# A change to a kernel

A Trainium2 kernel in raw Bass. Each change is traced through the code before it is run; then its result is given, and at the end why.

## The inputs

From the reference program:

~~~python
D_MODEL = 1024
BATCH = 1
SEQ = 512
DEPTH = 2
DEC_BATCH = 8
DEC_SEQ = 8
PAST_LEN = 1024
PAGE_SIZE = 128
HEAD_DIM = 64
GLA_HEADS = D_MODEL // 256
GLA_DV = 64
GLA_DK = 32
GLA_RANK = 16
GLA_TAU = 16.0
HGRN_HEADS = D_MODEL // 256
HGRN_DK = 64
HGRN_DV = 64
ATT_HEADS = D_MODEL // 128
DILATED_GROUPS = ((128, 1), (512, 4), (2048, 16))
WINDOW_MAX = 2048
ROT_DIM = HEAD_DIM // 4
ROPE_THETA = 500000.0
CHUNK = 64
D_FF = 2816
N_EXPERTS = 8
TOP_K = 2
D_FF_EXPERT = 1408
EPS = 1e-6
MIX_WIDTH = GLA_HEADS * GLA_DV + HGRN_HEADS * HGRN_DV + ATT_HEADS * HEAD_DIM
IN_SPLITS = (
    GLA_HEADS * GLA_DK,
    GLA_HEADS * GLA_DK,
    GLA_HEADS * GLA_DV,
    GLA_RANK,
    GLA_HEADS * GLA_DV,
    HGRN_HEADS * HGRN_DK,
    HGRN_HEADS * HGRN_DK,
    HGRN_HEADS * HGRN_DV,
    HGRN_HEADS * HGRN_DV,
    ATT_HEADS * HEAD_DIM,
    ATT_HEADS * HEAD_DIM,
    ATT_HEADS * HEAD_DIM,
)
N_IN = sum(IN_SPLITS)
N_DENSE = (DEPTH + 1) // 2
N_MOE = DEPTH // 2
~~~

The reference program's inputs, by name, type and shape:

~~~text
x_prompt: float32 [1, 512, 1024]
x_sample: float32 [8, 8, 1024]
state_gla: float32 [2, 8, 4, 32, 64]
state_hgrn: float32 [2, 8, 4, 64, 64]
cache_k_win: float32 [2, 8, 1024, 8, 64]
cache_v_win: float32 [2, 8, 1024, 8, 64]
norm_mix_g: float32 [2, 1024]
w_in: float32 [2, 1024, 3344]
gla_w_gate_up: float32 [2, 16, 128]
gla_b_gate: float32 [2, 128]
gla_norm_g: float32 [2, 64]
hgrn_lb_logits: float32 [2, 256]
hgrn_norm_g: float32 [2, 64]
attn_q_norm_g: float32 [2, 64]
attn_k_norm_g: float32 [2, 64]
w_out: float32 [2, 1024, 1024]
norm_ffn_g: float32 [2, 1024]
ffn_w_gate: float32 [1, 1024, 2816]
ffn_w_up: float32 [1, 1024, 2816]
ffn_w_down: float32 [1, 2816, 1024]
moe_w_router: float32 [1, 1024, 8]
moe_w_gate: float32 [1, 8, 1024, 1408]
moe_w_up: float32 [1, 8, 1024, 1408]
moe_w_down: float32 [1, 8, 1408, 1024]
~~~

## The kernel

This version passes the check below. Parts that the changes do not touch are left out, as marked.

~~~python
from contextlib import ExitStack
import numpy as np
import concourse.bass as bass
from concourse import mybir
F32 = mybir.dt.float32
F32R = mybir.dt.float32r
U32 = mybir.dt.uint32
ALU = mybir.AluOpType
ACT = mybir.ActivationFunctionType
AX = mybir.AxisListType
P = 128
D_MODEL, SEQ, DEPTH, NB, DEC, PAST = 1024, 512, 2, 8, 8, 1024
NS = NB * DEC
T = SEQ + NS
HALF = T // 2
KC = D_MODEL // P
TT = SEQ // P
# ... lines 18 to 23 left out
FE = 11
EXPERTS = (2, 8)
BLK = 16
NBLK = P // BLK
SUB = 4
R = 6
SLOT = FE * P
JOBS = [("lr", 0), ("bf", 0), ("bq", 1), ("aq", 0), ("bf", 1), ("gu", 0), ("bq", 0), ("ak", 0)]
# ... lines 32 to 41 left out
NJ = len(JOBS)
JOB_AT = {j: n for n, j in enumerate(JOBS)}
HAS_W = [k not in ("gu", "s", "r") for k, _ in JOBS]
HAS_ACT = [k in ("bf", "bq", "g", "c", "s") for k, _ in JOBS]
HAS_DVE = [k not in ("c", "bq", "g") for k, _ in JOBS]
# ... lines 47 to 58 stand in the diff
ITEMS = ([("eb", 0), ("kd", 0), ("qt", 0)] + [("kt", i) for i in range(1, NBLK)]
         + [("sj", 0), ("h8", 0), ("h4", 0)] + [("pj", j) for j in range(SUB)])
NI = len(ITEMS)
FIRST, REST = ITEMS[:2 + NBLK], ITEMS[2 + NBLK:]
EARLY = 5
# ... lines 64 to 87 left out
CT = 3
CT_HEADS = (4, 2, 2)
# ... lines 90 to 117 left out
    row = p % 32
# ... lines 119 to 158 left out
    for nh in (4, 2):
# ... lines 160 to 165 left out
def build(nc, d):
    ctx = ExitStack()
    with ctx:
        def sb(name, cols):
            return ctx.enter_context(nc.sbuf_tensor(name, [P, cols], F32))
        def sem(name):
            return ctx.enter_context(nc.semaphore(name))
        def tiles(ap, n):
            return ap.rearrange("p (n t) -> p n t", n=n)
        X = tiles(sb("residual", KC * T), KC)
        ring = tiles(sb("weight_ring", R * SLOT), R)
        C = sb("constants", NCONST)
        const = {n: C[:, o:o + w] for n, (o, w) in COFF.items()}
# ... lines 179 to 185 left out
        with ExitStack() as over:
            over.enter_context(nc.sbuf_tensor("below_proj_1", [P, (TT + 1) * D_MODEL + N_LIN], F32))
            Ph = tiles(over.enter_context(nc.sbuf_tensor("proj_in_hi", [P, KC * T], F32R)), KC)
            over.enter_context(nc.sbuf_tensor("below_proj_2", [P, 8 * T + N_PROJ], F32))
            Pl = tiles(over.enter_context(nc.sbuf_tensor("proj_in_lo", [P, KC * T], F32R)), KC)
            Uh, Ul = (tiles(over.enter_context(nc.sbuf_tensor(n, [P, 2 * 1024], F32R)), 2) for n in ("proj_weights_hi", "proj_weights_lo"))
        with ExitStack() as over:
            Hh, Hl = (tiles(over.enter_context(nc.sbuf_tensor(n, [P, KC * T], F32R)), KC) for n in ("ffn_in_hi", "ffn_in_lo"))
            hidh, hidl = (tiles(over.enter_context(nc.sbuf_tensor(n, [P, FE * T], F32R)), FE) for n in ("hidden_hi", "hidden_lo"))
            ft = tiles(over.enter_context(nc.sbuf_tensor("ffn_temps", [P, 4 * T], F32)), 4)
            Wh, Wl = (tiles(over.enter_context(nc.sbuf_tensor(n, [P, NSPLIT * SLOT], F32R)), NSPLIT) for n in ("weights_hi", "weights_lo"))
        with ExitStack() as over:
            over.enter_context(nc.sbuf_tensor("below_out_1", [P, (TT + 1) * D_MODEL], F32))
            Oh, Ol = (tiles(over.enter_context(nc.sbuf_tensor(n, [P, 2 * 1024], F32R)), 2) for n in ("out_weights_hi", "out_weights_lo"))
            over.enter_context(nc.sbuf_tensor("below_out_2", [P, N_LIN - 4096], F32))
            Ml, Mh = (tiles(over.enter_context(nc.sbuf_tensor(n, [P, KC * T], F32R)), KC) for n in ("mixed_lo", "mixed_hi"))
        with ExitStack() as over:
            over.enter_context(nc.sbuf_tensor("below_expert_1", [P, (TT + 1) * D_MODEL + N_LIN + KC * T + 64], F32))
            HTh, HTl = (tiles(over.enter_context(nc.sbuf_tensor(n, [P, FE * P], F32R)), FE) for n in ("hidden_turned_hi", "hidden_turned_lo"))
            over.enter_context(nc.sbuf_tensor("below_expert_2", [P, 8 * T - 64 - 2 * FE * P], F32))
            EWh, EWl = (tiles(over.enter_context(nc.sbuf_tensor(n, [P, NW * SLOT], F32R)), NW) for n in ("expert_weights_hi", "expert_weights_lo"))
            Xh, Xl = (tiles(over.enter_context(nc.sbuf_tensor(n, [P, KC * P], F32R)), KC) for n in ("item_in_hi", "item_in_lo"))
        V = tiles(sb("values", (TT + 1) * D_MODEL), TT + 1)
# ... lines 209 to 215 left out
        SCR = sb("scratch", N_SCR)
        def vec(L, name):
            o, w = VOFF[name]
            return VEC[:, L * NVEC + o:L * NVEC + o + w]
# ... lines 220 to 235 left out
        sq = tiles(SCR[:, 64:64 + 4 * T], 4)
        rinv = SCR[:, 5 * T:6 * T]
        (qe_, kdt_, kt_, qt, dring_, a_, kd, vbd, pring_) = carve(
            SCR, CT * T, (TT + 1) * P, (NBLK - 1) * SEQ, SEQ, 3 * T, 4 * T, T, 512, 2 * T)
        Qbd = [ring[:, i - 1, 1024:1024 + TT * 64] if i <= 5 else qt[:, (i - 6) * 256:(i - 5) * 256] for i in range(1, NBLK)]
# ... lines 241 to 243 left out
        Kt = kt_.rearrange("p (i c s) -> p i c s", i=NBLK - 1, c=TT)
        Dr = tiles(dring_, 3)
        A = tiles(a_, 4)
        Pr = tiles(pring_, 2)
        E_rows = Pr[:, 0, :]
        lent = [[(RING0[L] + U_IN + u) % R for u in range(2)] for L in range(DEPTH)]
        K4 = [[ring[:, lent[L][0], half * SEQ:half * SEQ + SEQ] for half in range(2)] for L in range(DEPTH)]
# ... lines 251 to 257 stand in the diff
        S0 = H[:, 4:8, :].rearrange("p a t -> p (a t)")[:, 768:768 + CT * NB * DV].rearrange(
# ... lines 259 to 267 left out
        PAIRS = 2
# ... lines 269 to 303 left out
        got, kept = ([qk_[:, o + 2 * st:o + 2 + 2 * st].bitcast(U32) for st in range(2)] for o in (40, 48))
# ... lines 305 to 313 stand in the diff
            return ps[:, 2 * k:2 * k + 2, 0:HALF]
# ... lines 315 to 321 stand in the diff
        stored_kv = sem("new_kv_out")
        lb_exp, lb_ready, eps_ready, kt_zero = (sem(n) for n in ("lb_exp", "lb_ready", "eps_ready", "kt_zeroed"))
        sq_ready, sq_added, sums_done, rinv_ready, h_ready = (sem(n) for n in (
# ... lines 325 to 330 stand in the diff
        lf_abs, lf_ready = sem("lf_abs"), sem("logf_ready")
# ... lines 332 to 335 left out
        kdt_ps, kdt_ready, a_ready, as_ready = (sem(n) for n in ("kdt_ps", "kdt_ready", "a_ready", "as_ready"))
        e_ready, at_done, ats_done = (sem(n) for n in (
            "in_block_rows", "in_block_spread", "in_block_spread_samples"))
        upd_done, s_ready, vbd_ready, vbd_used, supd_done, sn_ready = (sem(n) for n in (
# ... lines 340 to 351 left out
        pf_ready, phi_ready, uhi_ready, u_split = (sem(n) for n in (
# ... lines 353 to 373 left out
        def ud_ffn(L):
            return UD0[L] + NVU + U_OUT
        def pf_ffn(L):
# ... lines 377 to 385 stand in the diff
            return j if before is None else before * U_BODY + (U_FIRST + j)
# ... lines 387 to 403 left out
        for L in range(DEPTH):
# ... lines 405 to 426 left out
        def _(sp):
            for i in range(4):
                sp.dma_start(X[:, 2 * i:2 * i + 2, :], d["x"][:, 2 * i:2 * i + 2]).then_inc(x_in[i], 16)
            for dst, src in ((C[:, 0:P], d["consts"][:, 0:P]), (VEC[:, :], d["vecs"]), (LB[:, 16:20], d["lb_logits"]),
                             (WU[0:RANK, :], d["w_up"])):
                sp.dma_start(dst, src).then_inc(c_in, 16)
            def slot_for(n):
                if n >= R:
                    s, v = released[n - R]
                    sp.wait_ge(s, v)
                return n % R
            old_k, new_k = (d[x].rearrange("l b p h s -> (l b) p h s") for x in ("kcache", "ok_s"))
            old_v, new_v = (d[x].rearrange("l b p c e -> (l b) p c e") for x in ("vcache", "ov_s"))
            def shift(q, values):
                if values:
                    o, n_ = (x[bass.ds(q, 1)].rearrange("o p c e -> (o p) (c e)") for x in (old_v, new_v))
                    sp.dma_start(n_[0:P - 1], o[1:P]).then_inc(shifted, 16)
# ... lines 444 to 454 stand in the diff
                f = 0
                for kind, i in JOBS:
                    if kind in ("gu", "s", "r"):
# ... lines 458 to 474 stand in the diff
                        sp.wait_ge(sn_ready, CT * (L + 1))
# ... lines 476 to 480 left out
                    if part < 2:
                        src = d["kcache"][L, b][:, 2 * half:2 * half + 2]
                    else:
                        src = d["vcache"][L, b][:, 4 * half:4 * half + 4]
# ... lines 485 to 488 left out
                    else:
                        dst, src = (x.rearrange(form, a=2, b=2) for x, form in (
# ... lines 491 to 500 left out
                with sp.Fori(0, EXPERTS[L]) as e:
                    for j in range(U_EXP):
                        s = (base_ring + j) % R
                        sp.wait_ge(unit_done, e * U_EXP + (base_ud + j - R + 1))
                        if j < 2 * FE:
                            src = d["w_gu"][bass.ds(e * (2 * FE) + j, 1)].rearrange("o p c -> (o p) c")
# ... lines 507 to 511 left out
                        else:
                            src = d["w_dn"][bass.ds(e * KC + (j - 2 * FE), 1)].rearrange("o p c -> (o p) c")
# ... lines 514 to 537 left out
            for tt in range(TT + 1):
                rows = P if tt < TT else NS
                sp.wait_ge(xtok_ready, tt + 1)
                sp.dma_start(d["y"][tt * P:tt * P + rows], X_tok[0:rows, tt, :]).then_inc(y_first, 16)
            for tt in range(TT + 1):
                rows = P if tt < TT else NS
# ... lines 544 to 566 left out
        def _(pool):
            pool.wait_ge(rest_in, 16)
# ... lines 569 to 575 stand in the diff
                        op = nc.gpsimd.memset((K4[L][half], K8[L])[u], 0.0)
                op.then_inc(level_zero, 1)
                pool.wait_ge(pe_job, (L + 1) * NJ)
# ... lines 579 to 587 stand in the diff
                    Bb = B[:, ct, 0:SEQ].rearrange("p (n s) -> p n s", s=SUB)
                    for kind, i in items:
# ... lines 590 to 595 left out
                        if kind == "kt" and ct == 0:
                            nc.gpsimd.memset(Kt[:, i - 1, :, BLK * i:P], 0.0).then_inc(kt_zero, 1)
# ... lines 598 to 649 left out
                pool.dma_start(d["os_hgrn_p"][L], S[:, 1:3, 3, :]).then_inc(stored_s, 16)
# ... lines 651 to 656 stand in the diff
                    pool.dma_start(d["ov_s"][L, b][P - 1], V[DEC * b:DEC * b + DEC, TT, 512:1024]).then_inc(stored_kv, 16)
                pool.wait_ge(stored_kv, (L + 1) * 16 * (2 + 2 * NB))
                pool.wait_ge(stored_s, (L + 1) * 64)
                for n, k in enumerate(SPLIT_ORDER):
                    pool.wait_ge(mixhi_ready, 9 * L + n + 1)
                    w = T if k < 4 else SEQ
                    nc.gpsimd.tensor_tensor(Ml[:, k, 0:w], mix[:, k, 0:w], Mh[:, k, 0:w], ALU.subtract).then_inc(mixlo_ready, 1)
                pool.wait_ge(mixhi_ready, 9 * (L + 1))
                nc.gpsimd.tensor_tensor(Ml[:, 4:8, SEQ:T], mix[:, 4:8, SEQ:T], Mh[:, 4:8, SEQ:T], ALU.subtract).then_inc(mixlo_ready, 1)
                if L == 0:
                    for c in range(0, KC, 2):
                        pool.wait_ge(hhi_ready, c + 1)
                        nc.gpsimd.tensor_tensor(Hl[:, c, :], ft[:, c % 4, :], Hh[:, c, :], ALU.subtract).then_inc(h_ready, 2)
# ... lines 670 to 683 left out
            for tt in range(TT + 1):
                rows = P if tt < TT else NS
# ... lines 686 to 730 left out
        def _(act):
# ... lines 732 to 754 left out
            for L in range(DEPTH):
                def wait_mix(c, L=L):
                    if L == 0:
                        act.wait_ge(x_in[c // 2], 16)
                    else:
                        act.wait_ge(out_evac, pf_ffn(0) + KC + c + 1)
                def hi(u, L=L):
                    n = RING0[L] + u
                    if u >= 2:
                        act.wait_ge(*released[n - 2])
                    act.wait_ge(w_land[n % R], 16 * (n // R + 1))
                    nc.scalar.activation(Uh[:, u % 2, :], ring[:, n % R, 0:1024], ACT.Copy).then_inc(uhi_ready, 1)
                if L:
                    norm(2 * L, sq, rinv, wait_mix, 0, lambda: hi(0))
                else:
                    norm(2 * L, sq, rinv, wait_mix)
# ... lines 771 to 795 stand in the diff
# ... lines 796 to 802 left out
                    act.wait_ge(pe_job, L * NJ + n + 1)
                    src = pair((n + 1) % 4)
# ... lines 805 to 826 left out
                def exps(ct, items, L=L):
                    for kind, i in items:
                        n = L * CT * NI + ct * NI + ITEM_AT[(kind, i)]
                        D = Dr[:, n % 3, :]
                        if kind == "eb":
                            act.wait_ge(dve_job, (L + 1) * DVE_N[-1])
                            act.wait_ge(pe_job, (L + 1) * NJ)
                            if n >= 3:
                                act.wait_ge(term_ready, n - 2)
                            nc.scalar.activation(D, B[:, ct, :], ACT.Exp).then_inc(exp_ready, 1)
                            continue
                        act.wait_ge(diff_ready, (L * CT + ct) * (NI - 1) + ITEM_AT[(kind, i)])
                        if kind == "kd":
                            v = D
                        elif kind == "qt":
                            v = D[:, 0:SEQ].rearrange("p (c s) -> p c s", c=TT)[:, :, BLK:P]
                        elif kind == "kt":
                            v = D[:, 0:SEQ].rearrange("p (c s) -> p c s", c=TT)[:, :, 0:BLK * i]
                        elif kind == "pj":
                            v = D[:, 0:SEQ // SUB * (SUB - i)]
                        elif kind in ("h8", "h4"):
                            m = 8 if kind == "h8" else 4
                            halves = D[:, 0:SEQ].rearrange("p (n b s) -> p n b s", b=2, s=m)
                            nc.scalar.activation(halves[:, :, 0, :], halves[:, :, 0, :], ACT.Exp, scale=-1.0)
                            v = halves[:, :, 1, :]
                        else:
                            v = D[:, 0:SEQ]
                        nc.scalar.activation(v, v, ACT.Exp).then_inc(exp_ready, 1)
                def copy_kdt(ct, L=L):
                    act.wait_ge(kdt_ps, CT * L + ct + 1)
# ... lines 857 to 873 stand in the diff
# ... lines 874 to 968 left out
                def hi(e, j):
                    n, w = n0 + j, 1024 if j < 2 * FE else SLOT
                    act.wait_ge(w_land[n % R], e * (16 * U_EXP // R) + 16 * (n // R + 1))
                    if e or j >= NSPLIT:
                        act.wait_ge(unit_done, e * U_EXP + (ud_ffn(0) + j - NSPLIT + 1))
                    nc.scalar.activation(Wh[:, j % NSPLIT, 0:w], ring[:, n % R, 0:w], ACT.Copy).then_inc(whi_ready, 1)
# ... lines 975 to 1000 left out
            for tt in range(TT + 1):
                rows = P if tt < TT else NS
# ... lines 1003 to 1007 left out
            for tt in range(TT + 1):
                rows = P if tt < TT else NS
# ... lines 1010 to 1076 left out
        def _(pe):
# ... lines 1078 to 1085 left out
            def landed(n):
                pe.wait_ge(w_land[n % R], 16 * (n // R + 1))
                return ring[:, n % R, :]
# ... lines 1089 to 1095 stand in the diff
                    nc.tensor.matmul(ps[:, bank, col:col + P], const["ones"], const["ones"], start=True, stop=True, skip_group_check=True)
# ... lines 1097 to 1101 left out
            pe.wait_ge(c_in, 16 * 4)
            for L in range(DEPTH):
                if L:
                    pe.wait_ge(out_evac, pf_ffn(0) + EXPERTS[0] * KC)
# ... lines 1106 to 1140 stand in the diff
                            pe.wait_ge(act_job, L * ACT_N[-1] + ACT_N[m])
                        else:
                            pe.wait_ge(dve_job, L * DVE_N[-1] + DVE_N[m])
                    if HAS_W[n]:
# ... lines 1145 to 1153 left out
                    elif kind == "s":
                        pe.wait_ge(act_job, L * ACT_N[-1] + ACT_N[JOB_AT[("c", i)]])
                        op = gemm(out, const["bones"], e1s[:, i % 2, :], 0, 1)
                    else:
# ... lines 1158 to 1163 stand in the diff
                        nc.tensor.transpose(ps[:, 1, c * P:c * P + P], kd[:, c * P:c * P + P], const["ident"])
                    o = (ct > 0) * P
                    if ct:
# ... lines 1167 to 1176 stand in the diff
                    n_a = 8 * L + (0, 4, 6)[ct]
                    heads = [(h, chunk_rows(h, nh), ((0, 4, 6)[ct] + h) * DV) for h in range(nh)]
                    def off_blocks(n):
                        i, c = 1 + n // TT, n % TT
# ... lines 1181 to 1187 stand in the diff
                        for n in range(n_off):
# ... lines 1189 to 1198 stand in the diff
                        op = nc.tensor.matmul(ps[:, 1, 0:NS].rearrange("p (b t) -> p b t", b=NB), const["to_row"][:, BLK - 1 - j:BLK - 1 - j + P],
                                              sj[:, :, j, :], start=j == 0, stop=j == DEC - 1)
                    op.then_inc(prod_used, 1)
# ... lines 1202 to 1212 stand in the diff
                        pj = Pr[:, (j + 1) % 2, 0:SEQ // SUB * w].rearrange("p (n q s) -> p n q s", q=BLK // SUB, s=w)
                        for q in range(BLK // SUB):
                            row = q * SUB + j
                            op = nc.tensor.matmul(ps[:, 0, :].rearrange("p (n s) -> p n s", s=BLK)[:, :, row:row + w],
# ... lines 1217 to 1227 stand in the diff
                    q8 = Q8[L].rearrange("p (n s) -> p n s", s=8)
# ... lines 1229 to 1244 left out
                    def state_products(some):
                        for h, r, vo in some:
                            pe.wait_ge(vbd_ready, 8 * L + vo // DV + 1)
# ... lines 1248 to 1253 stand in the diff
                    if nh == 4:
                        pe.wait_ge(a_ready, n_a + 3)
                        idle_products(6, 3)
                        pe.wait_ge(s0_in[0], 16 * (L + 1))
                        pe.wait_ge(s0_in[1], 16 * (L + 1))
                    pe.wait_ge(a_ready, n_a + nh)
                    for k in range(nh // 2):
# ... lines 1261 to 1266 left out
                        pe.wait_ge(as_ready, CT * L + ct + 1)
# ... lines 1268 to 1275 left out
                        for b in range(NB):
                            t = DEC * b
                            for h, r, vo, o in both:
                                op = nc.tensor.matmul(ps[o, bs, t:t + DEC], S0[r, ct, b, :], Qe[r, ct, SEQ + t:SEQ + t + DEC],
                                                      start=False, stop=True, skip_group_check=True)
                        op.then_inc(o_done, 1)
                        if 2 * k + 2 < nh:
# ... lines 1283 to 1288 stand in the diff
                        nc.tensor.matmul(ps[:, OSS_BANK[k], :], const["bones"], osq, start=True, stop=True)
                    for k in range(nh // 2):
# ... lines 1291 to 1293 left out
                pe.wait_ge(sn_ready, CT * (L + 1))
# ... lines 1295 to 1487 left out
            for tt in range(TT + 1):
                rows = P if tt < TT else NS
# ... lines 1490 to 1495 left out
            nc.tensor.matmul(ps[:, 0, 0:40], const["before"], M, start=True, stop=True, skip_group_check=True)
# ... lines 1497 to 1583 left out
        def _(dve):
# ... lines 1585 to 1602 left out
            def lower_bound_inputs():
# ... lines 1604 to 1606 left out
                v.tensor_tensor(LB[:, 26:28], l1, LB[:, 28:30], ALU.subtract).then_inc(lb_ready, 1)
            def lower_bounds():
# ... lines 1609 to 1614 left out
                link(v.tensor_tensor(LB[:, 0:2], w0, w0, ALU.subtract))
                link(v.tensor_tensor(LB[:, 28:30], w0, w1, ALU.add))
                link(v.tensor_tensor(LB[:, 2:4], LB[:, 28:30], w0, ALU.subtract))
# ... lines 1618 to 1624 stand in the diff
                        add_square(0, sq, c)
                    dve.wait_ge(c_in, 16 * 4)
                    lower_bound_inputs()
# ... lines 1628 to 1643 stand in the diff
                        lo(1)
                if L == 0:
                    lower_bounds()
                v.memset(V[NS:P, TT, :], 0.0)
                for u in range(2, NV + 1):
# ... lines 1649 to 1655 stand in the diff
                        link(v.scalar_tensor_tensor(rtmp, B[:, 0, :], 0.0, rtmp, ALU.min, ALU.subtract))
# ... lines 1657 to 1663 left out
                    src = pair((n + 1) % 4)
                    s = n % 2
                    if kind in ("bf", "bq", "g", "s"):
                        dve.wait_ge(act_job, L * ACT_N[-1] + ACT_N[n])
# ... lines 1668 to 1671 left out
                    elif kind == "bf":
                        f, kk = e0[:, s, :], e1s[:, s, :]
# ... lines 1674 to 1697 left out
                def terms(ct, items, L=L):
                    nh = CT_HEADS[ct]
# ... lines 1700 to 1766 left out
                for ct in range(CT):
                    nh = CT_HEADS[ct]
                    terms(ct, REST[SOON:])
# ... lines 1770 to 1777 stand in the diff
                    n_at = 8 * L + (0, 4, 6)[ct]
                    for h in range(nh):
                        a3 = A[:, h, 0:SEQ].rearrange("p (c s) -> p c s", c=TT)
                        dve.wait_ge(at_done, n_at + h + 1)
# ... lines 1782 to 1788 stand in the diff
                    dve.wait_ge(upd_done, CT * L + ct + 1)
# ... lines 1790 to 1849 left out
                for c in range(NB + 2):
# ... lines 1851 to 1877 left out
                    if c >= NB:
# ... lines 1879 to 1883 left out
# ... lines 1884 to 1889 stand in the diff
                    v.tensor_tensor(split(X[:, m, :]), split(X[:, m, :]), pair(p % 4), ALU.add).then_inc(out_evac, 1)
# ... lines 1891 to 1897 left out
                def lo(e, j):
                    n, w = RING0[0] + U_IN + U_OUT + j, 1024 if j < 2 * FE else SLOT
                    dve.wait_ge(whi_ready, e * U_EXP + (j + 1))
                    v.tensor_tensor(Wl[:, j % NSPLIT, 0:w], ring[:, n % R, 0:w], Wh[:, j % NSPLIT, 0:w], ALU.subtract).then_inc(w_split, 1)
# ... lines 1902 to 2054 left out
def lay_inputs(i):
# ... lines 2056 to 2069 left out
    parts = [np.split(w_in[L], cuts, axis=1) for L in range(DEPTH)]
    feat, val = [], []
    for L in range(DEPTH):
        a_q, a_k, a_v, a_lr, a_g, b_q, b_f, b_i, b_g, c_q, c_k, c_v = parts[L]
        wide_lr = np.concatenate([a_lr, np.zeros((D_MODEL, P - RANK), a_lr.dtype)], 1)
        by_kind = {"lr": wide_lr, "bf": b_f, "aq": a_q, "ak": a_k, "bq": b_q, "g": np.concatenate([a_g, b_g], 1),
# ... lines 2076 to 2082 stand in the diff
    gates, ups, downs = [], [], []
    for h in range(2):
        gates.append(i["ffn_w_gate"][0][:, h * half:(h + 1) * half])
# ... lines 2086 to 2096 left out
    for L in range(DEPTH):
# ... lines 2098 to 2135 left out
~~~

## The check

Each version is built for the chip and then run in the instruction-level simulator with its race detector on. The run must end, and the outputs must be finite and agree with the reference within bounds. A version can fail by a data race, a semaphore race, a deadlock, NaN or inf, wrong values, a read of memory that it has not written, or a refusal by the build. The simulator fills memory that was never written with NaN and refuses most reads of bytes that still belong to an earlier tile. The race detector takes semaphore waits and drains, with what follows from them, as order. Queue order serves between TensorE's matmuls and transposes, except in the row-tile case below; on another engine it does not order a compute instruction's write after an earlier compute instruction's read, whatever the distance. It also counts as data races, when nothing orders them, two engines on one PSUM bank and 32-partition quadrant, reads included; two matmuls from different row tiles of one tiling mode into one bank and quadrant; and two Pool instructions in which different Q7 cores both read or both write the same 16 partitions, the cores being counted from each operand's start partition. A wait on an engine's compute instruction covers its earlier compute instructions. Most reads of SBUF or PSUM bytes last written under another tensor's name are refused, padding included.

## Change 1, to the kernel above

~~~diff
--- before.py
+++ after.py
@@ -47,12 +47,16 @@
 ACT_N = np.cumsum(HAS_ACT).tolist()
 DVE_N = np.cumsum(HAS_DVE).tolist()
 NFEAT = sum(HAS_W)
-NV = 8
-U_IN = NV + NFEAT
+NV = 4
+N_SPLIT_IN = NV + NFEAT
+U_IN = N_SPLIT_IN + NV
+LATE = 5
+N_VAL = TT + 1 + LATE
+LATE_TILE, LATE_BANK = (0, 1, 2, TT, 3), (3, 0, 3, 7, 6)
 U_OUT = KC
 U_EXP = 2 * FE + KC
 RING0 = [0, U_IN + U_OUT + EXPERTS[0] * U_EXP]
-NVU = NV - 2
+NVU = NV - 1
 UD0 = [0, NVU + U_OUT + EXPERTS[0] * U_EXP]
 UD_ITEMS = UD0[1] + NVU + U_OUT
 PF0 = [0, U_OUT + EXPERTS[0] * KC]
@@ -251,7 +255,6 @@
         K8, Q8, Q4 = ([ring[:, lent[L][1], a:e] for L in range(DEPTH)] for a, e in ((0, SEQ), (SEQ, SEQ + SEQ // 2), (SEQ + SEQ // 2, 2 * SEQ)))
         norm_at = [[(A[:, 2 * k, 0:SEQ], A[:, 2 * k + 1, 0:SEQ], Pr[:, k % 2, SEQ:T]) for k in ks] for ks in ((0, 1), (1,), (1,))]
         AT_BANK = ((1, 2, 3, 0), (3, 0), (3, 0))
-        ATS_AT = (0, 4 * P // 2, 4 * P // 2)
         OSS_BANK = (7, 0)
         KDS_BANK = (2, 4, 4)
         S = H[:, 4:8, :].rearrange("p a t -> p (a t)")[:, 0:CT * 4 * DV].rearrange("p (c k v) -> p c k v", c=CT, k=4)
@@ -305,9 +308,12 @@
         put = [qk_[:, 44 + 2 * st:46 + 2 * st].bitcast(U32) for st in range(2)]
         slot_w = [qk_[:, 45 + 2 * st:46 + 2 * st] for st in range(2)]
         PART = ((0, P), (1, CAP2))
+        x_kept = nc.dram_tensor("residual_kept", (P, KC, T), F32, kind="Internal").ap()
         xd = nc.dram_tensor("normed_rows", (T + CAP, D_MODEL), F32, kind="Internal").ap()
         tab = nc.dram_tensor("slot_table", ((MAX_ITEMS + 1) * CAP, 2), U32, kind="Internal").ap()
         ps = ctx.enter_context(nc.psum_tensor("ps", [P, 8, 512], F32))
+        ATS = [[ps[0:NS, 4 + h, 0:NS] for h in range(4)]] + [[ps[0:NS, 7, h * NS:h * NS + NS] for h in range(2)]] * 2
+        ATS_ALL = [ps[0:NS, 4:8, 0:NS]] + [ps[0:NS, 7, 0:2 * NS].rearrange("p (h s) -> p h s", h=2)] * 2
         def sq_slot(c):
             return 1 + (c - 1) % 3 if c else 0
         def pair(k):
@@ -315,7 +321,7 @@
         def split(ap):
             return ap.rearrange("p (a t) -> p a t", a=2)
         router_in = sem("router_in")
-        x_in, c_in, rest_in, w_land = [sem(f"x_or_paired_piece_in{i}") for i in range(PAIRS)] + [sem(f"x_in{i}") for i in range(PAIRS, 4)], sem("vectors_in"), sem("consts_in"), [sem(f"weights_in{i}") for i in range(R)]
+        x_in, c_in, rest_in, w_land = [sem(f"x_or_paired_piece_in{i}") for i in range(PAIRS)] + [sem(n) for n in ("x_in2_or_residual_kept", "x_in3_or_residual_back")], sem("vectors_in"), sem("consts_in"), [sem(f"weights_in{i}") for i in range(R)]
         s0_in = [sem("gla_state_in"), sem("hgrn_state_in")]
         piece_in = [sem(f"cache_piece_in{i}") for i in range(NPC - PAIRS)]
         stored_s, shifted = sem("states_out"), sem("caches_shifted")
@@ -325,6 +331,7 @@
             "sq_ready", "squares_added", "squares_or_logits_summed", "rinv_ready", "h_ready"))
         h_odd = sem("odd_h_lo_ready")
         v_ready, v_half = sem("v_ready"), sem("v_product")
+        x_spilled, x_back = x_in[2], x_in[3]
         unit_done, pe_job, act_job, dve_job = (sem(n) for n in ("unit_done", "pe_job", "act_job", "dve_job"))
         out_evac = sem("out_evac")
         dch, ach = sem("dve_chain"), sem("act_chain")
@@ -377,9 +384,9 @@
             return PF0[L] + U_OUT
         released = []
         for L in range(DEPTH):
-            for half in range(2):
-                released += [(unit_done, UD0[L] + 3 * half + u + 1) for u in range(3)] + [(v_half, 10 * L + 5 * half + 5)]
+            released += [(unit_done, UD0[L] + u + 1) for u in range(3)] + [(v_half, N_VAL * L + TT + 1)]
             released += [(pe_job, L * NJ + n + 1) for n in range(NJ) if HAS_W[n]]
+            released += [(v_half, N_VAL * (L + 1))] * NV
             released += [(unit_done, UD0[L] + NVU + OUT_ORDER.index(u) + 1) for u in range(U_OUT)]
             released += [(unit_done, UD0[L] + NVU + U_OUT + u + 1) for u in range(EXPERTS[0] * U_EXP if L == 0 else 0)]
         def item_unit(before, j):
@@ -444,11 +451,17 @@
                 else:
                     o, n_ = (x[bass.ds(q, 1)].rearrange("o p h s -> (o p) h s") for x in (old_k, new_k))
                     sp.dma_start(n_[:, :, 0:PAST - DEC], o[:, :, DEC:PAST]).then_inc(shifted, 16)
+            def keep_residual(u):
+                for c in range(3) if u == 0 else (u + 2,) if u < KC - 2 else ():
+                    sp.wait_ge(out_evac, pf_ffn(0) + KC + c + 1)
+                    sp.dma_start(x_kept[:, c], X[:, c, :]).then_inc(x_spilled, 16)
             for L in range(DEPTH):
                 n = RING0[L]
                 for u in range(NV):
                     s = slot_for(n)
                     sp.dma_start(ring[:, s, 0:1024], d["w_v"][L, u]).then_inc(w_land[s], 16)
+                    if L:
+                        keep_residual(u)
                     if L == 0 and u == 1:
                         sp.dma_start(C[:, P:], d["consts"][:, P:]).then_inc(rest_in, 16)
                     n += 1
@@ -458,17 +471,24 @@
                         continue
                     s = slot_for(n)
                     sp.dma_start(ring[:, s, 0:1024], d["w_feat"][L, f]).then_inc(w_land[s], 16)
+                    if L:
+                        keep_residual(NV + f)
                     f += 1
                     n += 1
                     if f % 3 == 0 and 1 <= f // 3 <= 6:
                         k = f // 3 - 1
                         shift((0, 13)[L] + k // 2, k % 2)
+                for u in range(NV):
+                    s = slot_for(n)
+                    sp.dma_start(ring[:, s, 0:1024], d["w_v"][L, NV + u]).then_inc(w_land[s], 16)
+                    n += 1
                 if L == 1:
                     sp.dma_start(tab.rearrange("(a b) c -> a (b c)", a=16), d["no_slots"]).then_inc(spare_in, 16)
                     sp.dma_start(xd[T:T + CAP], d["no_rows"]).then_inc(spare_in, 16)
                     sp.dma_start(d["y"][T:T + CAP], d["no_rows"]).then_inc(y_first, 16)
                 for u in range(2, R):
                     slot_for(n + u)
+                sp.dma_start(X, x_kept if L else d["x"]).then_inc(x_back, 16)
                 for at, (b, part) in enumerate(piece_order):
                     m, slot = cache_piece(L, b, part)
                     if at == PAIRS:
@@ -569,7 +589,7 @@
             for L in range(DEPTH):
                 for c in range(1, KC):
                     pool.wait_ge(phi_ready, L * KC + c + 1)
-                    nc.gpsimd.tensor_tensor(Pl[:, c, :], sq[:, c % 4, :], Ph[:, c, :], ALU.subtract).then_inc(h_ready, 1)
+                    nc.gpsimd.tensor_tensor(Pl[:, c, :], X[:, c, :], Ph[:, c, :], ALU.subtract).then_inc(h_ready, 1)
                 for u in range(2):
                     pool.wait_ge(*released[RING0[L] + U_IN + u - R])
                     for half in range(2 - u):
@@ -579,9 +599,8 @@
                 pool.dma_start(S0[:, 0, :, :], d["s0_gla"][L]).then_inc(s0_in[0], 16)
                 pool.dma_start(S0[:, 1:3, :, :], d["s0_hgrn"][L]).then_inc(s0_in[1], 16)
                 pool.wait_ge(dve_job, (L + 1) * DVE_N[-1])
-                pool.wait_ge(v_ready, 10 * (L + 1))
+                pool.wait_ge(v_ready, N_VAL * L + TT + 1)
                 pool.dma_start(d["ok_p"][L], QK[:, 4:8, 0:SEQ]).then_inc(stored_kv, 16)
-                pool.dma_start(d["ov_p"][L], V[:, 0:TT, 512:1024]).then_inc(stored_kv, 16)
                 def differences(ct, items, L=L):
                     Bp = B[:, ct, 0:SEQ].rearrange("p (c s) -> p c s", c=TT)
                     Bs = B[:, ct, SEQ:T].rearrange("p (b s) -> p b s", b=NB)
@@ -651,6 +670,8 @@
                 pool.wait_ge(sn_ready, CT * (L + 1))
                 pool.dma_start(d["os_gla_s"][L], S0[:, 0, :, :]).then_inc(stored_s, 16)
                 pool.dma_start(d["os_hgrn_s"][L], S0[:, 1:3, :, :]).then_inc(stored_s, 16)
+                pool.wait_ge(v_ready, N_VAL * (L + 1))
+                pool.dma_start(d["ov_p"][L], V[:, 0:TT, 512:1024]).then_inc(stored_kv, 16)
                 for b in range(NB):
                     s = SEQ + DEC * b
                     pool.dma_start(d["ok_s"][L, b][:, :, PAST - DEC:PAST], QK[:, 4:8, s:s + DEC]).then_inc(stored_kv, 16)
@@ -771,25 +792,30 @@
                     hi(0)
                 for c in range(KC):
                     act.wait_ge(pf_ready, L * KC + c + 1)
-                    nc.scalar.activation(Ph[:, c, :], sq[:, c % 4, :], ACT.Copy).then_inc(phi_ready, 1)
+                    nc.scalar.activation(Ph[:, c, :], X[:, c, :], ACT.Copy).then_inc(phi_ready, 1)
                     if c == 1:
                         hi(1)
                 if L == 0:
                     act.wait_ge(lb_ready, 1)
                     nc.scalar.activation(LB[:, 20:24], LB[:, 24:28], ACT.Exp).then_inc(lb_exp, 1)
-                for n in range(10):
-                    if n % 5 == 0:
-                        for u in ((2, 3, 4), (5, 6, 7, 8))[n // 5]:
-                            hi(u)
-                    act.wait_ge(v_half, 10 * L + n + 1)
-                    half, tt = n // 5, n % 5
+                for u in range(2, NV + 1):
+                    hi(u)
+                for tt in range(TT + 1):
+                    act.wait_ge(v_half, N_VAL * L + tt + 1)
                     rows = P if tt < TT else NS
-                    if L and n == 0:
+                    if L and tt == 0:
                         act.wait_ge(stored_kv, 16 * (2 + 2 * NB))
-                    nc.scalar.activation(V[0:rows, tt, half * 512:half * 512 + 512], ps[P - rows:P, n % 8, :],
-                                         ACT.Copy).then_inc(v_ready, 1)
+                    nc.scalar.activation(V[0:rows, tt, 0:512], ps[P - rows:P, tt, :], ACT.Copy).then_inc(v_ready, 1)
+                def late_values(n, L=L):
+                    act.wait_ge(v_half, N_VAL * L + TT + 2 + n)
+                    if n == 3:
+                        for h in range(2):
+                            op = nc.scalar.activation(V[0:NS, TT, 512 + 256 * h:768 + 256 * h], ps[NS * h:NS * h + NS, LATE_BANK[n], 0:256], ACT.Copy)
+                    else:
+                        op = nc.scalar.activation(V[:, LATE_TILE[n], 512:1024], ps[:, LATE_BANK[n], :], ACT.Copy)
+                    op.then_inc(v_ready, 1)
                 for n, (kind, i) in enumerate(JOBS):
-                    if HAS_W[n] and NV + sum(HAS_W[:n]) + 1 < U_IN:
+                    if HAS_W[n] and NV + sum(HAS_W[:n]) + 1 < N_SPLIT_IN:
                         hi(NV + sum(HAS_W[:n]) + 1)
                     if not HAS_ACT[n]:
                         continue
@@ -857,17 +883,25 @@
                     nc.scalar.activation(KdT[:, 0:TT, :], ps[:, 1, :].rearrange("p (c s) -> p c s", c=TT), ACT.Copy)
                     o = (ct > 0) * P
                     nc.scalar.activation(KdT[0:NS, TT, :], ps[0:NS, KDS_BANK[ct], o:o + P], ACT.Copy).then_inc(kdt_ready, 1)
-                exps(0, FIRST)
+                exps(0, FIRST[:EARLY])
+                late_values(0)
+                exps(0, FIRST[EARLY:])
+                late_values(1)
                 copy_kdt(0)
                 exps(0, REST[:SOON])
+                late_values(2)
                 for ct in range(CT):
                     exps(ct, REST[SOON:])
+                    if ct == 1:
+                        late_values(3)
                     if ct + 1 < CT:
                         exps(ct + 1, FIRST[:EARLY])
                     act.wait_ge(prod_used, (CT * L + ct + 1) * N_ROW)
                     nc.scalar.activation(E_rows, ps[:, 0:2, :].rearrange("p a t -> p (a t)")[:, 0:T], ACT.Copy).then_inc(e_ready, 1)
                     if ct + 1 < CT:
                         exps(ct + 1, FIRST[EARLY:])
+                    if ct == 1:
+                        late_values(4)
                     m0, np2 = (0, 2, 3)[ct], CT_HEADS[ct] // 2
                     for k in range(np2):
                         osq, _, osq_s = norm_at[ct][k]
@@ -1089,7 +1123,7 @@
             def split_unit(n, kn):
                 L = n >= RING0[1]
                 u = n - RING0[L]
-                pe.wait_ge(u_split, L * U_IN + u + 1)
+                pe.wait_ge(u_split, L * N_SPLIT_IN + u + 1)
                 return [x[:, u % 2, :].rearrange("p (k c) -> p k c", k=kn) for x in (Uh, Ul)]
             def idle_products(n, bank, col=0):
                 for _ in range(n):
@@ -1106,35 +1140,30 @@
                 norm(2 * L, sq)
                 idle_products(18, 7)
                 ring_n = RING0[L]
-                for half in range(2):
-                    for u in range(4):
-                        w = split_unit(ring_n, 2)
-                        ring_n += 1
-                        for kk in range(2):
-                            k = 2 * u + kk
-                            if half == 0:
-                                if k == 0:
-                                    pe.wait_ge(h_odd, 5 * L + 1)
-                                else:
-                                    pe.wait_ge(h_ready, L * (2 * KC - 1) + k)
-                            for tt in range(5):
-                                n = half * 5 + tt
-                                if k == 0 and n >= 8:
-                                    pe.wait_ge(v_ready, 10 * L + n - 7)
-                                t = tt * P if tt < TT else T - P
-                                h = [x[:, k, t:t + P] for x in (Ph, Pl)]
-                                for m, (x, y) in enumerate(((0, 0), (0, 1), (1, 0))):
-                                    op = nc.tensor.matmul(ps[:, n % 8, :], h[x], w[y][:, kk, :],
-                                                          start=k == 0 and m == 0, stop=k == KC - 1 and m == 2)
-                                if k == KC - 1:
-                                    op.then_inc(v_half, 1)
-                        if u < 3:
-                            op.then_inc(unit_done, 1)
+                for u in range(NV):
+                    w = split_unit(ring_n, 2)
+                    ring_n += 1
+                    for kk in range(2):
+                        k = 2 * u + kk
+                        if k == 0:
+                            pe.wait_ge(h_odd, 5 * L + 1)
+                        else:
+                            pe.wait_ge(h_ready, L * (2 * KC - 1) + k)
+                        for tt in range(TT + 1):
+                            t = tt * P if tt < TT else T - P
+                            h = [x[:, k, t:t + P] for x in (Ph, Pl)]
+                            for m, (x, y) in enumerate(((0, 0), (0, 1), (1, 0))):
+                                op = nc.tensor.matmul(ps[:, tt, :], h[x], w[y][:, kk, :],
+                                                      start=k == 0 and m == 0, stop=k == KC - 1 and m == 2)
+                            if k == KC - 1:
+                                op.then_inc(v_half, 1)
+                    if u < NV - 1:
+                        op.then_inc(unit_done, 1)
                 pe.wait_ge(rest_in, 16)
                 for n, (kind, i) in enumerate(JOBS):
                     out = pair((n + 1) % 4)
                     if n < 4:
-                        pe.wait_ge(v_ready, 10 * L + (4, 6, 8, 10)[n])
+                        pe.wait_ge(v_ready, N_VAL * L + (4, 5, 5, 5)[n])
                     else:
                         m = n - 4
                         if JOBS[m][0] in ("bf", "bq", "g", "c", "s"):
@@ -1158,6 +1187,20 @@
                         pe.wait_ge(dve_job, L * DVE_N[-1] + DVE_N[JOB_AT[("s", i)]])
                         op = gemm(out, const["rot"], QK[:, i, :], 0, 1)
                     op.then_inc(pe_job, 1)
+                late_w = [landed(ring_n + u) for u in range(NV)]
+                ring_n += NV
+                def late_values(n, ks):
+                    if LATE_TILE[n] < TT:
+                        parts = [(ps[:, LATE_BANK[n], :], LATE_TILE[n] * P, 0)]
+                    else:
+                        parts = [(ps[NS * h:NS * h + NS, LATE_BANK[n], 0:256], SEQ, 256 * h) for h in range(2)]
+                    for k in ks:
+                        for out, t, c in parts:
+                            w = out.shape[-1]
+                            op = nc.tensor.matmul(out, X[:, k, t:t + out.shape[0]], late_w[k // 2][:, k % 2 * 512 + c:k % 2 * 512 + c + w],
+                                                  start=k == 0, stop=k == KC - 1, skip_group_check=True)
+                    if KC - 1 in ks:
+                        op.then_inc(v_half, 1)
                 def turn_kd(ct, L=L):
                     pe.wait_ge(term_ready, L * CT * NI + ct * NI + ITEM_AT[("kd", 0)] + 1)
                     for c in range(TT):
@@ -1167,10 +1210,13 @@
                         pe.wait_ge(osq_ready, 4 * L + (0, 1, 3)[ct])
                     nc.tensor.transpose(ps[0:NS, KDS_BANK[ct], o:o + P], kd[:, SEQ:T], const["ident"]).then_inc(kdt_ps, 1)
                 pe.wait_ge(dve_job, (L + 1) * DVE_N[-1])
+                pe.wait_ge(act_job, L * ACT_N[-1] + ACT_N[NJ - 2])
+                late_values(0, range(KC))
                 pe.wait_ge(act_job, (L + 1) * ACT_N[-1])
-                idle_products(18, 3)
+                late_values(1, range(KC))
                 turn_kd(0)
-                idle_products(6, 3)
+                pe.wait_ge(v_ready, N_VAL * L + TT + 1 + 1)
+                late_values(2, range(KC))
                 for ct in range(CT):
                     nh = CT_HEADS[ct]
                     it0 = L * CT * NI + ct * NI
@@ -1181,7 +1227,8 @@
                         pe.wait_ge(term_ready, it0 + ITEM_AT[("kt", i)] + 1)
                         w = nh * BLK
                         m = P if i * BLK > P // 2 else P // 2
-                        return nc.tensor.matmul(ps[0:m, 4 + c, i * w:i * w + w], Kt[:, i - 1, c, 0:m], Qbd[i - 1][:, c * w:c * w + w],
+                        o = i * w + c * NBLK * w
+                        return nc.tensor.matmul(ps[0:m, 4 + o // 512, o % 512:o % 512 + w], Kt[:, i - 1, c, 0:m], Qbd[i - 1][:, c * w:c * w + w],
                                                 start=True, stop=True)
                     n_off = TT * (NBLK - 1)
                     if ct == 0:
@@ -1189,10 +1236,9 @@
                             op = off_blocks(n)
                             if n == n_off - 1:
                                 op.then_inc(off_done, 1)
-                            if n % TT == TT - 1:
-                                idle_products(1, 3)
                     pe.wait_ge(kdt_ready, CT * L + ct + 1)
-                    idle_products(*((10, 1, NS) if ct else (2, 3)))
+                    if ct:
+                        idle_products(10, 1, NS)
                     pe.wait_ge(term_ready, it0 + ITEM_AT[("sj", 0)] + 1)
                     sj = Pr[:, 0, 0:SEQ].rearrange("p (b s t) -> p b s t", b=NB, s=DEC)
                     for j in range(DEC):
@@ -1202,11 +1248,16 @@
                     if ct:
                         idle_products(4, 1, NS)
                         pe.wait_ge(orinv_ready, 4 * L + (2, 3)[ct - 1])
-                        idle_products(10, 1, NS)
+                        if ct == 1:
+                            late_values(3, range(KC))
+                        else:
+                            idle_products(10, 1, NS)
                         pe.wait_ge(mixl_ready, 4 * L + (2, 3)[ct - 1])
                         for n in range(n_off):
                             op = off_blocks(n)
                         op.then_inc(off_done, 1)
+                    else:
+                        pe.wait_ge(v_ready, N_VAL * L + TT + 1 + 3)
                     for j in range(SUB):
                         pe.wait_ge(term_ready, it0 + ITEM_AT[("pj", j)] + 1)
                         w = SUB - j
@@ -1217,11 +1268,15 @@
                                                   const["to_row"][:, BLK - 1 - row:BLK - 1 - row + P], pj[:, :, q, :],
                                                   start=row == 0, stop=j == SUB - 1, skip_group_check=True)
                         op.then_inc(prod_used, 1)
-                        idle_products(3, 3)
+                        if ct == 1:
+                            late_values(4, (j,))
+                        else:
+                            idle_products(3, 3)
                     pe.wait_ge(e_ready, CT * L + ct + 1)
-                    o = ATS_AT[ct]
+                    if ct == 1:
+                        pe.wait_ge(v_ready, N_VAL * L + TT + 1 + 4)
                     for h, r, vo in heads:
-                        op = nc.tensor.matmul(ps[0:NS, 4 + h, o:o + NS], const["of_row8"][r], E_rows[r, SEQ:T], start=True, stop=True)
+                        op = nc.tensor.matmul(ATS[ct][h], const["of_row8"][r], E_rows[r, SEQ:T], start=True, stop=True)
                     op.then_inc(ats_done, 1)
                     for h, r, vo in heads:
                         nc.tensor.matmul(ps[:, AT_BANK[ct][h], :], const["of_row16"][r], E_rows[r, 0:SEQ], start=True, stop=False, skip_group_check=True)
@@ -1248,6 +1303,8 @@
                             nc.tensor.matmul(ps[r, 2, :], KdT[0:NS, TT, r], vbds[vo // DV % 2][0:NS, :], start=True, stop=True).then_inc(vbd_used, 1)
                     if nh == 4:
                         pe.wait_ge(a_ready, n_a + 2)
+                    elif ct == 1:
+                        late_values(4, range(SUB, KC))
                     else:
                         idle_products(6, 2)
                     state_products(heads[:2])
@@ -1283,6 +1340,8 @@
                             state_products(heads[2:])
                     if ct + 1 < CT:
                         turn_kd(ct + 1)
+                    if ct == 1:
+                        pe.wait_ge(v_ready, N_VAL * (L + 1))
                     for k in range(nh // 2):
                         osq = norm_at[ct][k][0]
                         pe.wait_ge(osq_ready, 4 * L + (0, 2, 3)[ct] + k + 1)
@@ -1618,7 +1677,7 @@
                 link(v.tensor_scalar(oml, lb, -1.0, 1.0, ALU.mult, ALU.add))
             for L in range(DEPTH):
                 def lo(u, L=L):
-                    dve.wait_ge(uhi_ready, L * U_IN + u + 1)
+                    dve.wait_ge(uhi_ready, L * N_SPLIT_IN + u + 1)
                     v.tensor_tensor(Ul[:, u % 2, :], ring[:, (RING0[L] + u) % R, 0:1024], Uh[:, u % 2, :], ALU.subtract).then_inc(u_split, 1)
                 if L == 0:
                     for c in range(1, KC - 1):
@@ -1628,16 +1687,14 @@
                 else:
                     lo(0)
                 dve.wait_ge(rinv_ready, 2 * L + 1)
+                if L:
+                    dve.wait_ge(x_spilled, 16 * (KC + 1))
                 for c in range(KC):
-                    if c == 4:
-                        dve.wait_ge(h_odd, 5 * L + 1)
-                    if c > 4:
-                        dve.wait_ge(h_ready, L * (2 * KC - 1) + c - 4)
-                    v.scalar_tensor_tensor(sq[:, c % 4, :], X[:, c, :], vec(L, "g_mix")[:, c:c + 1], rinv,
+                    v.scalar_tensor_tensor(X[:, c, :], X[:, c, :], vec(L, "g_mix")[:, c:c + 1], rinv,
                                            ALU.mult, ALU.mult).then_inc(pf_ready, 1)
                     if c == 1:
                         dve.wait_ge(phi_ready, L * KC + 1)
-                        v.tensor_tensor(Pl[:, 0, :], sq[:, 0, :], Ph[:, 0, :], ALU.subtract).then_inc(h_odd, 1)
+                        v.tensor_tensor(Pl[:, 0, :], X[:, 0, :], Ph[:, 0, :], ALU.subtract).then_inc(h_odd, 1)
                         if L == 0:
                             lo(0)
                     if c == 3:
@@ -1649,7 +1706,7 @@
                     lo(u)
                 dve.wait_ge(rest_in, 16)
                 for n, (kind, i) in enumerate(JOBS):
-                    if HAS_W[n] and NV + sum(HAS_W[:n]) + 1 < U_IN:
+                    if HAS_W[n] and NV + sum(HAS_W[:n]) + 1 < N_SPLIT_IN:
                         lo(NV + sum(HAS_W[:n]) + 1)
                     if (kind, i) == ("c", 1):
                         dve.wait_ge(lf_ready, 2 * L + 1)
@@ -1770,8 +1827,7 @@
                     if ct + 1 < CT:
                         terms(ct + 1, FIRST)
                     dve.wait_ge(ats_done, CT * L + ct + 1)
-                    o = ATS_AT[ct]
-                    v.tensor_tensor(A[0:NS, 0:nh, SEQ:T], ps[0:NS, 4:4 + nh, o:o + NS],
+                    v.tensor_tensor(A[0:NS, 0:nh, SEQ:T], ATS_ALL[ct],
                                     const["mask8"][0:NS, :].rearrange("p (o s) -> p o s", o=1).to_broadcast([NS, nh, NS]),
                                     ALU.mult).then_inc(as_ready, 1)
                     dve.wait_ge(off_done, CT * L + ct + 1)
@@ -1782,7 +1838,7 @@
                         link(v.tensor_tensor(a3, ps[:, AT_BANK[ct][h], :].rearrange("p (c s) -> p c s", c=TT),
                                              const["mask16"].rearrange("p (o s) -> p o s", o=1).to_broadcast([P, TT, P]), ALU.mult))
                         for r, i0 in ((slice(0, P // 2), 1), (slice(P // 2, P), NBLK // 2 + 1)):
-                            off = ps[r, 4:8, 0:NBLK * nh * BLK].rearrange("p c (i h t) -> p c i h t", i=NBLK, h=nh)[:, :, i0:NBLK, h, :]
+                            off = ps[r, 4:4 + nh, :].rearrange("p a t -> p (a t)").rearrange("p (c i h t) -> p c i h t", c=TT, i=NBLK, h=nh)[:, :, i0:NBLK, h, :]
                             a4 = a3[r, :, i0 * BLK:P].rearrange("p c (i t) -> p c i t", t=BLK)
                             op = v.tensor_tensor(a4, a4, off, ALU.add)
                         op.then_inc(a_ready, 1)
@@ -1884,6 +1940,7 @@
                         v.tensor_copy(m4[0:DH], o[0:DH, :, :, 0:DEC])
                         v.tensor_copy(m4[DH:P], o[DH:P, :, :, DEC:2 * DEC]).then_inc(smix_ready, 1)
                         out_lo(g)
+                dve.wait_ge(x_back, 16 * (L + 2))
                 for p in range(U_OUT):
                     m = OUT_ORDER[p]
                     dve.wait_ge(unit_done, UD0[L] + NVU + p + 1)
@@ -2076,7 +2133,7 @@
                    "c": np.concatenate([c_q, c_k], 1)}
         feat.append(unit(np.concatenate([by_kind[kind][:, j * P:j * P + P] for (kind, j), w in zip(JOBS, HAS_W) if w], 1)))
         v = np.concatenate([a_v, b_i, c_v], 1)
-        val.append(v.reshape(4, 2, P, 2, 512).transpose(3, 0, 2, 1, 4).reshape(NV, P, 1024))
+        val.append(v.reshape(4, 2, P, 2, 512).transpose(3, 0, 2, 1, 4).reshape(2 * NV, P, 1024))
     out["w_feat"], out["w_v"] = (f(np.stack(a)) for a in (feat, val))
     out["w_out"] = np.stack([unit(i["w_out"][L]) for L in range(DEPTH)])
     half = FE * P
~~~

### Trace

1. Hunks in order.
- Constants: NV 8 to 4, N_SPLIT_IN, U_IN, LATE, N_VAL = 9, LATE_TILE, LATE_BANK, NVU.
- ATS_AT is replaced by the ATS/ATS_ALL views. `x_kept` is a new DRAM tensor.
- `x_in[2]` and `x_in[3]` are reused as x_spilled and x_back.
- `released` is rebuilt.
- SP: residual spill, four late value units, reload of X.
- Pool: Pl is formed from X; the `ov_p` store moves.
- Act: Ph from X, five early evacuations, `late_values` evacuations.
- PE: first value half only, late matmuls in banks 3, 0, 3, 7, 6, repacked off blocks, ATS in bank 7 for ct 1 and 2.
- DVE: X normalised in place, waits for x_spilled and x_back, new ATS/off reads.
- Host: reshape with 2 * NV.

2. Ring arithmetic. By the splits, features are lr 1, bf 2, bq 2, aq 1, ak 1, g 4, c 8, so NFEAT = 19. U_IN was 27 and is 4+19+4 = 27, so RING0 keeps its values. `released` per layer is 3+1+19+4 = 27 entries before the out units, which agrees. NVU = 3 matches `if u < NV - 1`. With N_SPLIT_IN = 23, Act issues hi(0) to hi(4), then hi(5) to hi(22) in the jobs. Each count L*23+u+1 is met, by DVE `lo` and by PE `split_unit` alike. hi(5) waits for `(v_half, 9L+5)`, which PE raises after unit 3 with no need of unit 5.

3. Lent slots. Late units are 23 to 26, in slots 5, 0, 1, 2 at L=0. The lent slots are 27%6=3 and 28%6=4, last held by units 21 and 22, both features. Pool waits `released[RING0[L] + U_IN + u - R]`, indices 21 and 22, which are pe_job entries. The memsets therefore do not touch late weights. The part of Qbd in the ring sits in columns 1024 and up, outside a 1024-column unit.

4. Can X be overwritten before it is kept? At L=1, u=0 spills c=0,1,2, u=1..3 spill 3,4,5, and NV+f = 4, 5 spill 6, 7. That is eight DMAs. With the first load x_in[2] ends at 16*9 = 144, exactly `16 * (KC + 1)`, so only all of them meet the wait. Each spill first waits for out_evac of its own c. The slots SP needs on the way (units 0 to 5 of layer 1) were released by layer 0's last expert units, so SP is not held by DVE's own wait.

5. Readers of the old X at L=0: the squares precede rinv_ready, which DVE waits for. The in-place write has identical input and output patterns. Act reads X[c] after pf_ready, Pool after phi_ready. DVE's own read of X[:,0] follows a wait on phi_ready, itself after pf_ready, so the same-engine read after write is covered.

6. Is the reload too early? Before `sp.dma_start(X, ...)` SP runs slot_for(n+2..n+5), released indices 23 to 26, all `(v_half, 9(L+1))`. The PE instruction that reaches it is the last late matmul in PE order, so all X reads by PE are over. Ph and Pl reads are over too, since PE consumed them through h_odd and h_ready. The DRAM write of x_kept precedes through DVE's wait on 144, then pf_ready, then PE. DVE waits 16*(L+2): 32, then 48, against 16 + 16 + 16 on x_in[3]. At L=0 the reload reads `d["x"]`, with the same [P, KC, T] shape as the first load.

7. Early values. Banks 0 to 4 hold tt 0 to 4. Job 0 uses pair 1 (banks 2, 3) and waits for v_ready 4; job 1 (banks 4, 5) waits for 5; jobs 2 and 3 wait for 5. Every evacuated bank is covered. Host layout: the first axis is the column half, so units 0 to 3 are columns 0:512 and 4 to 7 are c_v. The slice `k % 2 * 512 + c` matches [P, 2, 512].

8. Late 0 goes to bank 3. NJ is 36 by the inferred counts: job 32 used banks 2 and 3, job 35 banks 0 and 1. The waits cover all DVE jobs and Act jobs through 34, enough for bank 3. Late 1 in bank 0 comes after all Act jobs. Late 2 in bank 3 waits for v_ready 9L+6, the evacuation of late 0. Before pj writes bank 0 and the idle products write bank 3, PE waits for 9L+8, three late evacuations. turn_kd(0) uses banks 1 and 2 and sj bank 1, while Act may be reading 0 or 3: disjoint.

9. Late 3, bank 7, ct=1. Outputs are ps[0:64] and ps[64:128], 64 stationary columns each, in disjoint quadrants, so the two `start` flags do not clear each other, by the Trainium skill's "PSUM — Partial Sum Buffer": clearing is per bank and written quadrant. Bank 7's last owner was the ct=0 sum of squares. `orinv_ready` is awaited just before. ATS for ct=1 reuses bank 7 after v_ready 9L+9. For ct=2, `orinv_ready` 4L+3 has been awaited.

10. Off blocks, ct=1: w=32, o = 32i+256c. i=1,c=0 gives bank 4 column 32; i=7,c=1 gives 480; i=7,c=3 gives 992, bank 5 column 480 to 512. None crosses a bank. DVE reads banks 4 and 5 as c=4, i=8, h=2, t=16, 1024 elements. For nh=4, o = 64i+512c gives the old layout, 2048 elements. ATS at ct=0 sits in columns 0:64, below i=1.

11. Late 4, bank 6, ct=1: matmuls k=0..3 in the pj loop, 4..7 before the state products. No other group opens in bank 6 as printed, and mixl_ready has been awaited. Could the o product of ct=1 use bank 6 before Act evacuates it? The bank choice is in left-out lines 1261 to 1275 and stays unseen. PE waits for 9(L+1) only after the o products, so this is the one bank the page does not close.

12. Deadlock. Act: FIRST[:5], late 0, rest of FIRST, late 1, copy_kdt, SOON, late 2. PE produces late 0, late 1 and turn_kd(0), then asks for late 0's evacuation, which needs only early exps. At ct=1 Act's late 3 follows the pj exps; PE issues late 3 before pj and needs no later Act work. PE then waits for e_ready, which follows late 3. Late 4's evacuation follows exps(2, FIRST), whose DVE terms precede the ats_done wait in DVE order. PE's remaining late 4 matmuls do not depend on Act after that point. No cycle shows.

13. V. The ct loop reads columns 0:512 (vo up to 7*64). Late columns 512:1024 are stored by Pool after v_ready 9(L+1), and PE waits for the same before leaving ct=1. At L=1 Act waits for stored_kv 16*(2+2*NB) before any V write. The store count stays 2 + 2*NB. DVE's memset covers rows 64 and up only.

14. Weighing. No certain fault appears. The riskiest new access is the late use of X after in-place normalisation, closed by the slot_for waits on v_half and DVE's `x_back` wait. The residual doubt is bank 6 against the unseen o bank. The forecast is a pass.

Verdict before the run: it passes the check (chance of passing: 77 in 100).

### Result

The version failed with a data race.

~~~text
PsumBankConflict: PSUM bank conflict (core 0): PE WRITE(ps) and the earlier PE WRITE(ps) both use PSUM bank 7, partitions 0-31, and nothing orders them: the earlier instruction is PE instruction #1423 and engine PE is only synchronized with PE instructions through #1421. PSUM collision: two Tensor Engine matmuls from different row tiles (stationary operands at SBUF partitions 0 and 64, tiling mode 64x64) write the same PSUM bank quadrant (partitions 0-63 and 0-63) without ordering. The PE array runs different row tiles of one tiling mode concurrently; on trn2 this is NRT error 1004 (PSUM_COLLISION) at 4 or more fp32 columns per matmul and silently wrong sums at 1-2 columns.
Prior Instruction I-5275 :  PE Matmult wait:S[v_ready]>=9 out=[dt.float32@ps_set+3584:[[4096, 64], [1, 64]]] in=[dt.float32@scratch_set+12096:[[12736, 64], [1, 64]], dt.float32@constants_set+4921:[[4985, 64], [1, 64]]] start_tensor_calc=True stop_tensor_calc=True tile_size=(64, 64) tile_position=(0, 0) 
Current Instruction I-5276 :  PE Matmult out=[dt.float32@ps_set+3648:[[4096, 64], [1, 64]]] in=[dt.float32@scratch_set+827200:[[12736, 64], [1, 64]], dt.float32@constants_set+323961:[[4985, 64], [1, 64]]] start_tensor_calc=True stop_tensor_calc=True tile_size=(64, 64) tile_position=(64, 0)  update:S[in_block_spread_samples]++1
~~~

## Trying a fix

I-5275 and I-5276 are the two `ATS[ct][h]` matmuls of `ct` 1. The output offsets, +3584 and +3648 fp32, are bank 7 columns 0 and 64, both on partitions 0-63. With `nh` 2 the heads contract over SBUF partitions 0-63 and 64-127, so they are row tiles 0 and 64 of mode 64x64, which queue order does not separate. The old `4 + h` gave each head its own bank; the new `ATS` line puts both in bank 7, for `ct` 1 and 2. Banks 4 and 5 are now filled by off blocks and bank 6 holds late value 4, so a completion wait between the heads is the repair that keeps the packing. Head 0 must therefore raise `ats_done` itself, making five increments a layer, and the DVE wait must follow.

~~~diff
--- before.py
+++ after.py
@@ -1277,5 +1277,9 @@
                         pe.wait_ge(v_ready, N_VAL * L + TT + 1 + 4)
                     for h, r, vo in heads:
+                        if ct and h:
+                            pe.wait_ge(ats_done, 5 * L + 2 * ct)
                         op = nc.tensor.matmul(ATS[ct][h], const["of_row8"][r], E_rows[r, SEQ:T], start=True, stop=True)
+                        if ct and h == 0:
+                            op.then_inc(ats_done, 1)
                     op.then_inc(ats_done, 1)
                     for h, r, vo in heads:
@@ -1827,5 +1831,5 @@
                     if ct + 1 < CT:
                         terms(ct + 1, FIRST)
-                    dve.wait_ge(ats_done, CT * L + ct + 1)
+                    dve.wait_ge(ats_done, 5 * L + 2 * ct + 1)
                     v.tensor_tensor(A[0:NS, 0:nh, SEQ:T], ATS_ALL[ct],
                                     const["mask8"][0:NS, :].rearrange("p (o s) -> p o s", o=1).to_broadcast([NS, nh, NS]),
~~~

Head 1 now starts after head 0 has completed, at counts 5L+2 and 5L+4; DVE waits for 5L+1, 5L+3 and 5L+5, so each count is reached by PE alone and no cycle arises. Later increments come after the PE waits or after DVE's results. The second `start` clears only bits, and nothing accumulates there. The risks are a left-out use of `ats_done` and a hidden second fault, bank 6 against the unseen output banks being the likeliest. Chance of passing: 80 in 100.

The patched version passed the check.

The pass confirms that ordering head 1 after head 0 in bank 7 is enough; the patched version was not run on a chip. The patch cures the fault and keeps the packing, giving up the overlap of the two row tiles. "Head 0 must therefore raise `ats_done` itself" is too strong: another semaphore would also do. "Bank 6 holds late value 4" is true at `ct` 1, not at `ct` 2.

## Why change 1 failed

The rule is in the stated check, in the message and in the Trainium skill's "PSUM — Partial Sum Buffer": queue order serves between TensorE's matmuls and transposes except across row tiles, and two row tiles of one tiling mode may not write one bank and quadrant without order between them. Before the change each head had its own bank, `ps[0:NS, 4 + h, o:o + NS]`, which kept the row tiles apart.

On a chip. A chip would be harmed: the same page measured PSUM_COLLISION for two row tiles in one bank and quadrant at 4 or more fp32 columns, and these outputs have 64.

The trace in hindsight. The forecast was wrong. Step 9 is where it missed. It asked who owned bank 7 before and wrote "ATS for ct=1 reuses bank 7 after v_ready 9L+9", a wait that puts Act's read of late 3 before both products and says nothing of their order against each other. It never set the two products of the `for h, r, vo in heads` loop against each other. Step 9 did check quadrants for late 3, but only for cleared bits, not for row tiles. The row slice in `const["of_row8"][r]` and the removed separate banks were the signs to follow.

Step 1 is also false where it gives N_VAL = 9: `N_VAL = TT + 1 + LATE` is 4 + 1 + 5 = 10. The multiples of L in the v_half and v_ready counts of steps 2, 6, 8, 9, 11 and 13 should therefore be 10L, and 9(L+1) should be 10(L+1). This has no part in the failure, and the message's `v_ready>=9` is the L=0 value of 10L+9.

Step 11 is false where it calls bank 6 "the one bank the page does not close", since bank 7 was open too, and so is "No certain fault appears" in step 14. Step 8's job figures rest, as it says, on an inferred NJ, since the full JOBS list is left out. Step 14 named bank 6 as the residual doubt. The message does not concern it, and the check of the patched version reported nothing there.

To carry over. When a change puts the outputs of several matmuls into one PSUM bank and quadrant, compare the start partitions of their stationary slices: different row tiles of one tiling mode need separate banks or quadrants, or a wait or an explicit drain between them, because TensorE queue order does not separate them.
